# A change to a kernel

A Trainium2 kernel in raw Bass. Each change is traced through the code before it is run; then its result is given, and at the end why.

## The inputs

From the reference program:

~~~python
D_MODEL = 1024
BATCH = 1
SEQ = 256
DEPTH = 1
CTX_LEN = 256
GRID_W = 64
D_RNN = 1024
RNN_HEADS = 4
RNN_HEAD_DIM = D_RNN // RNN_HEADS
CONV_W = 4
LRU_C = 8.0
D_POOL = 1024
POOL_WINDOWS = (2, 4, 8, 16)
POOL_GROUP = D_POOL // len(POOL_WINDOWS)
IN_COLS = 2 * D_RNN + D_POOL + 2 * D_MODEL
N_EXPERTS = 32
TOP_K = 4
D_FF = 1024
SWIGLU_LIMIT = 7.0
SWIGLU_ALPHA = 1.702
EPS = 1e-6
kernel_name = 'hybrid_rglru_pool_moe_block'
_drawn_inputs = setup_inputs
def setup_inputs(seed: int = 0) -> dict:
    key = jax.random.key(seed)
    ks = iter(jax.random.split(key, 40))
    f32 = jnp.float32
    L = DEPTH
    def nrm(shape, scale):
        return jax.random.normal(next(ks), shape, f32) * scale
    def gain(shape):
        return 1.0 + 0.05 * jax.random.normal(next(ks), shape, f32)
    u = jax.random.uniform(next(ks), (L, 2, D_RNN), f32, minval=0.9, maxval=0.999)
    a0 = u ** (1.0 / LRU_C)
    lam = jnp.log(a0) - jnp.log1p(-a0)
    return {
        'x': nrm((BATCH, SEQ, D_MODEL), 1.0),
        'c': nrm((BATCH, D_MODEL), 1.0),
        'ctx': nrm((BATCH, CTX_LEN, D_MODEL), 1.0),
        'c_ctx': nrm((D_MODEL,), 1.0),
        'w_mod': nrm((L, D_MODEL, 6 * D_MODEL), 0.5 * D_MODEL ** -0.5),
        'b_mod': nrm((L, 6 * D_MODEL), 0.02),
        'norm_pre_mix': gain((L, D_MODEL)),
        'norm_post_mix': gain((L, D_MODEL)),
        'norm_pre_ffn': gain((L, D_MODEL)),
        'norm_post_ffn': gain((L, D_MODEL)),
        'w_in': nrm((L, D_MODEL, IN_COLS), D_MODEL ** -0.5),
        'conv_w': nrm((L, CONV_W, D_RNN), CONV_W ** -0.5),
        'conv_b': nrm((L, D_RNN), 0.02),
        'lru_wa': nrm((L, 2, RNN_HEADS, RNN_HEAD_DIM, RNN_HEAD_DIM), RNN_HEAD_DIM ** -0.5),
        'lru_ba': nrm((L, 2, D_RNN), 0.02),
        'lru_wx': nrm((L, 2, RNN_HEADS, RNN_HEAD_DIM, RNN_HEAD_DIM), RNN_HEAD_DIM ** -0.5),
        'lru_bx': nrm((L, 2, D_RNN), 0.02),
        'lru_lambda': lam,
        'pool_w': nrm((L, len(POOL_WINDOWS), POOL_GROUP, POOL_GROUP), POOL_GROUP ** -0.5),
        'pool_scale': 1.0 + 0.1 * jax.random.normal(next(ks), (L, D_POOL), f32),
        'w_rnn_proj': nrm((L, D_RNN, D_MODEL), D_RNN ** -0.5),
        'w_pool_proj': nrm((L, D_POOL, D_MODEL), D_POOL ** -0.5),
        'w_out': nrm((L, D_MODEL, D_MODEL), D_MODEL ** -0.5),
        'router_w': nrm((L, D_MODEL, N_EXPERTS), D_MODEL ** -0.5),
        'router_b': nrm((L, N_EXPERTS), 0.01),
        'exp_w1': nrm((L, N_EXPERTS, D_MODEL, 2 * D_FF), D_MODEL ** -0.5),
        'exp_b1': nrm((L, N_EXPERTS, 2 * D_FF), 0.02),
        'exp_w2': nrm((L, N_EXPERTS, D_FF, D_MODEL), D_FF ** -0.5),
        'exp_b2': nrm((L, N_EXPERTS, D_MODEL), 0.02),
    }
def setup_inputs(seed=0):
    import zlib
    import numpy as np
    out = dict(_drawn_inputs(seed))
    spreads = {}
    factors = {'norm_post_ffn': 4.13, 'lru_ba': 8.0, 'lru_bx': 8.0, 'exp_b1': 8.0, 'exp_b2': 8.0}
    for name, (base, spread) in spreads.items():
        noise = np.random.default_rng([zlib.crc32(name.encode()), seed]).standard_normal(out[name].shape)
        drawn = base * np.exp(spread * noise) if base else spread * noise
        out[name] = __import__('jax').numpy.asarray(drawn.astype(out[name].dtype))
    for name, factor in factors.items():
        out[name] = (out[name] * factor).astype(out[name].dtype)
    return out
~~~

## The kernel

This version passes the check below. Parts that the changes do not touch are left out, as marked.

~~~python
from contextlib import ExitStack
import numpy as np
import concourse.bass as bass
from concourse import mybir
F32 = mybir.dt.float32
I32 = mybir.dt.int32
U32 = mybir.dt.uint32
ALU = mybir.AluOpType
ACT = mybir.ActivationFunctionType
AX = mybir.AxisListType
ds = bass.ds
P = 128
D = 1024
KT = D // P
SEQ = 256
CTX = 256
TOK = CTX + SEQ
TT = SEQ // P
HEADS = 4
ROW = 64
ROWS = SEQ // ROW
PAD = 8
PROW = ROW + 2 * PAD
CONV = 4
E = 32
TOPK = 4
SLOTS = 64
MORE = 16
FILL = (3, 0, 1)
CPI = 6
FETCHED = 2
TWICE = 15
NP = E + 1
FIXED = NP - 2
LAST = (E - 2) * CPI
ITEMS = NP + MORE
EPS = 1e-6
LIMIT = 7.0
ALPHA = 1.702
CHUNK = 256
CW = KT * CHUNK
BANK = 512
HALF = 512
NSLOT = 18
ACC, TMP, WIN, UT, XC, M2, ROWS_AT = 0, 2, 6, 8, 10, 16, 17
RING_SLOTS = [12, 13, 14, 15]
RING = len(RING_SLOTS)
MOD_SLOTS = RING_SLOTS + [ACC, ACC + 1, TMP, TMP + 1]
OUT_SLOTS = [XC, XC + 1, ACC, ACC + 1]
PAIRS = [UT, WIN, TMP, TMP + 2, RING_SLOTS[2], RING_SLOTS[0], XC, ACC, M2]
WSLOTS = len(PAIRS)
RING_CHUNKS = 4 + 2 * HEADS + 4 + 12 + 1 + 8
GM_SLOTS = [ROWS_AT, M2, XC, XC + 1]
GM_AT = [0, 1, 0, 1, 0, 1, 0, 2, 3, 0, 2, 3, 0, 2, 3, 0]
GM_EARLY = 7
ROWS1 = [("c", 8), ("c_ctx", 8), ("norm_pre_mix", 8), ("norm_post_mix", 8), ("norm_pre_ffn", 8),
         ("norm_post_ffn", 8), ("b_mod", 48), ("conv_w", 32)]
ROWS2 = [("conv_b", 8), ("lru_ba", 16), ("lru_bx", 16), ("lru_lambda", 16), ("pool_scale", 8)]
COL = {}
for _rows, _base in ((ROWS1, 0), (ROWS2, P)):
    _at = _base
    for _name, _n in _rows:
        COL[_name] = _at
        _at += _n
NVEC = P + 64
# ... lines 66 to 79 left out
    return plan
def build(nc, I, out):
    ctx = ExitStack()
    with ctx:
        def sb(name, shape, dt=F32):
            return ctx.enter_context(nc.sbuf_tensor(name, shape, dt))
        def sem(name):
            return ctx.enter_context(nc.semaphore(name))
        arena = sb("arena", [P, NSLOT * CW])
        def slot(n, w=CW):
            return arena[:, n * CW:n * CW + w]
        vtokb = sb("vtokb", [P, 2048])
        x1b = sb("x1b", [P, 2048])
        temps = sb("temps", [P, 4096])
        RB_at = -(-nc.sbuf_base // 32) * 32
        RB = sb("RB", [P, 1408])
        hot = sb("hot", [P, 640])
        b2buf = sb("b2buf", [P, D])
        g2row = sb("g2row", [P, D])
        psum = [ctx.enter_context(nc.psum_tensor(f"bank{b}", [P, BANK], F32)) for b in range(8)]
        ident = sb("ident", [P, P])
        ones = sb("ones", [P, P])
        upper = sb("upper", [P, P])
        slotno = sb("slotno", [P, 512])
        ecol = sb("ecol", [P, 96])
        rcol = sb("rcol", [P, 96])
        jcol = sb("jcol", [P, 1])
        icnt = sb("icnt", [P, 4 * ROW])
        vstage = sb("vstage", [P, 2 * P])
        vecT = sb("vecT", [P, NVEC])
        modT = sb("modT", [P, 32])
        sT = sb("sT", [P, 32 * KT])
        small = sb("small", [P, 160])
        lamw = sb("lamw", [P, 8 * 16])
        amod = sb("amod", [P, 2 * KT])
        stat = sb("stat", [P, 32])
        b1r = sb("b1r", [P, HALF])
        bsel = sb("bsel", [P, 4 * SLOTS])
        rw = sb("rw", [P, KT * E])
        rb = sb("rb", [P, E])
        sh2T = sb("sh2T", [P, KT])
        tabE = sb("tabE", [1, ITEMS], I32)
        tabR = sb("tabR", [1, ITEMS], I32)
        more = sb("more", [1, 1], I32)
        rank = sb("rank", [P, TT * E])
        comb = sb("comb", [P, TT * E])
        xin = arena[:, XC * CW:(XC + 2) * CW].rearrange("p (t d) -> p t d", t=4)
        xc = arena[:, XC * CW:(XC + 2) * CW].rearrange("p (j t) -> p j t", j=KT)
        uT = arena[:, UT * CW:(UT + 2) * CW].rearrange("p (j t) -> p j t", j=KT)
        m1 = temps[:, 0:2048]
        m2 = slot(M2)
        ypT = temps[:, 2048:4096].rearrange("p (j t) -> p j t", j=KT)
        mgT = m1.rearrange("p (j t) -> p j t", j=KT)
        hT = vtokb[:, :].rearrange("p (j t) -> p j t", j=KT)
        gT = x1b[:, :].rearrange("p (j t) -> p j t", j=KT)
        x1 = x1b[:, :].rearrange("p (t d) -> p t d", t=TT)
        vtok = vtokb[:, :].rearrange("p (t d) -> p t d", t=TT)
        mG = temps[:, 2048:4096].rearrange("p (t d) -> p t d", t=TT)
        vT = temps[:, 0:2048].rearrange("p (j t) -> p j t", j=KT)
        scratch = slot(M2, D)
        modrow = temps[:, 0:HALF]
        iotaI = nc.alloc_sbuf_tensor_at("iotaI", [P, 512], I32, offset=RB_at)
        acc = [slot(ACC), slot(ACC + 1)]
        row = {"g1": slot(ROWS_AT, D), "sc2": arena[:, ROWS_AT * CW + D:(ROWS_AT + 1) * CW], "sh2": b2buf[:, :], "g2": g2row[:, :]}
        ACC_ROWS = [("g1", "sh2"), ("sc2", "g2")]
        o = WIN * CW
        GP = 2 * ROWS * PROW
        xpp = arena[:, o:o + 4 * GP].rearrange("p (g r q) -> p g r q", g=4, q=PROW)
        winA = arena[:, o + 4 * GP:o + 5 * GP].rearrange("p (r q) -> p r q", q=PROW)
        winB = arena[:, o + 5 * GP:o + 6 * GP].rearrange("p (r q) -> p r q", q=PROW)
        CP = CTX + CONV - 1
        xrp = RB[:, 0:4 * CP].rearrange("p (b s t) -> p b s t", b=2, s=2)
        def tmp(n):
            a = TMP * CW + n * 1024
            return arena[:, a:a + 1024].rearrange("p (j t) -> p j t", j=2)
        thr, thi, tnh, rt, amul, bb, hs = (tmp(n) for n in range(7))
        dec = thr
        brow = {g: arena[:, TMP * CW + n * D:TMP * CW + (n + 1) * D] for n, g in enumerate(("g1", "sh2", "sc2", "g2"))}
        nrow = {g: arena[:, TMP * CW + (n + 4) * D:TMP * CW + (n + 5) * D] for n, g in enumerate(("g1", "sc2", "g2"))}
        wpair = [arena[:, n * CW:(n + 2) * CW] for n in PAIRS]
        w1_at = [w.rearrange("p (r n) -> p r n", r=2) for w in wpair]
        w2_at = [w.rearrange("p (r n) -> p r n", r=4) for w in wpair]
        sh2rw = RB[:, 0:KT * E].rearrange("p (k e) -> p k e", k=KT)
        sh2sum = RB[:, KT * E:KT * E + E]
        lg = RB[:, 0:64].rearrange("p (t e) -> p t e", t=TT)
        mx = RB[:, 64:80].rearrange("p (t k) -> p t k", t=TT)
        ixf = RB[:, 80:96].rearrange("p (t k) -> p t k", t=TT)
        ew = RB[:, 96:104].rearrange("p (t k) -> p t k", t=TT)
        mask = RB[:, 128:192].rearrange("p (t e) -> p t e", t=TT)
        oh = RB[:, 192:448].rearrange("p (t k e) -> p t k e", t=TT, k=TOPK)
        ohw = RB[:, 448:704].rearrange("p (t k e) -> p t k e", t=TT, k=TOPK)
        cnt = RB[0:MORE, 704:736]
        ovr = RB[0:MORE, 736:832].rearrange("p (r e) -> p r e", r=3)
# ... lines 173 to 180 left out
        place = RB[0:MORE, 480:512]
        same = RB[0:MORE, 544:576]
        pick, away, back = (RB[0:MORE, 512 + n:513 + n] for n in range(3))
        ixu = sb("ixu", [P, 16], U32)
        b2s = b2buf[0:E, :]
        rank_v = rank[:, :].rearrange("p (t e) -> p t e", t=TT)
        comb_v = comb[:, :].rearrange("p (t e) -> p t e", t=TT)
        sel = hot[:, 0:128].rearrange("p (t c) -> p t c", t=TT)
        selw = hot[:, 128:384].rearrange("p (t c) -> p t c", t=TT)
        gt = hot[:, 384:640]
        xg = temps[:, 0:512].rearrange("p (h j c) -> p h j c", h=2, j=4)
        xgt = temps[:, 512:1024]
        actT = temps[:, 1024:1536].rearrange("p (h j c) -> p h j c", h=2, j=4)
        yS = temps[:, 1536:2048]
        glu, sg, lin, actf = (temps[:, 2048 + q * HALF:2560 + q * HALF] for q in range(4))
        mout = temps[:, 0:2048].rearrange("p (t d) -> p t d", t=TT)
        wo_w = [slot(n).rearrange("p (k n) -> p k n", k=2) for n in OUT_SLOTS]
        bselq = bsel[:, :].rearrange("p (q c) -> p q c", q=4)
        ring_landed = [sem(f"ring_landed{r}") for r in range(RING)]
        expert_landed = [sem(f"expert_landed{n}") for n in range(WSLOTS)]
        vecs_landed, tokens_landed, late_landed = sem("vecs_landed"), sem("tokens_landed"), sem("late_landed")
        xres_landed, b2_landed = sem("xres_landed"), sem("b2_landed")
        w_used = sem("w_used")
        mod_landed = [sem(f"mod_landed{n}") for n in range(KT)]
        gm_landed = [sem(f"gm_landed{q}") for q in range(4)]
        mod_used, mod_turned, gm_done, uT_act, uT_dve = (
            sem(n) for n in ("mod_used", "mod_turned", "gm_done", "uT_act", "uT_dve"))
        modrow_ready, coef_read, wo_landed, wo_done = (
            sem(n) for n in ("modrow_ready", "coef_read", "wo_landed", "wo_done"))
        mout_ready = sem("mout_ready")
        cnt_done, cnt_read = sem("cnt_done"), sem("cnt_read")
        ct_done, ct_read = sem("ct_done"), sem("ct_read")
        brow_landed, rows_ready = sem("brow_landed"), sem("rows_ready")
        sh2_turned, sh2_ready, rb_summed, w_ready, gather_half = (
            sem(n) for n in ("sh2_turned", "sh2_ready", "rb_summed", "w_ready", "gather_half"))
# ... lines 216 to 219 left out
        job_done = sem("job_done")
# ... lines 221 to 229 left out
        ssq2_ready, var2, root2, x1_ready, v_ready, ssq3_ready, var3, root3 = (
            sem(n) for n in ("ssq2_ready", "var2", "root2", "x1_ready", "v_ready", "ssq3_ready", "var3", "root3"))
# ... lines 232 to 242 left out
        number, reads = {}, {"A": 0, "V": 0}
# ... lines 244 to 250 left out
        JOBS = len(read_at)
        TAIL_BANK = {("rk", 0): 6, ("vt", 2): 0, ("vt", 3): 1, ("lg", 1): 7, ("rk", 1): 6}
        BANK_AFTER = {("rk", 0): ("vt", 1), ("lg", 1): ("lg", 0), ("rk", 1): ("rk", 0)}
        def bank_of(kind, n):
            return psum[TAIL_BANK.get((kind, n), 4 + number[kind, n] % 4)]
        def read_of(kind, n):
            reader, count = read_at[number[kind, n]]
            return (read_act if reader == "A" else read_dve), count
        def cols(w, c):
            return w[:, c * CHUNK:(c + 1) * CHUNK].rearrange("(k p) n -> p k n", p=P)
# ... lines 261 to 283 left out
        def chunk_of(kind, n):
            return slot(RING_SLOTS[chunk_no[kind, n] % RING])
        def chunk_used(n):
            kind, m = next(key for key, c in chunk_no.items() if c == n)
            if kind == "lru":
                return gates_done, m + 1
            if kind in ("xr", "pw"):
                m += {"xr": 1, "pw": 3}[kind]
            return job_done, number[kind, m] + 1
        NF = len(chunks)
        assert NF == RING_CHUNKS
        assert [chunk_no["rp", c] % RING for c in range(4)] == [1, 2, 3, 0]
        def place_of(i):
            return i if i <= TWICE else i - 1
        def place_done(q):
            return q if q < TWICE else q + 1
        def load_no(i, c):
            return (place_of(i) if isinstance(i, int) else E - 2) * CPI + c
        def slot_of(i, c):
            return load_no(i, c) % WSLOTS
        def landed_at(i, c):
            if isinstance(i, int):
                return 16 * (load_no(i, c) // WSLOTS + 1)
            return i * 16 + 16 * ((LAST + c) // WSLOTS + 1 - FIXED)
        def expert_src(e, c):
            if c < 4:
                return I["exp_w1"][0, ds(e, 1), c * 256:(c + 1) * 256, :].rearrange("a (p r) n -> p (a r) n", r=2)
            return I["exp_w2"][0, ds(e, 1), (c - 4) * 512:(c - 3) * 512, :].rearrange("a (p r) n -> p (a r) n", r=4)
        def load_vectors(eng, names):
            for name, n in names:
                src = I[name]
                while len(src.shape) > 1:
                    src = src.rearrange({2: "a b -> (a b)", 3: "a b c -> (a b c)"}[len(src.shape)])
                src = src.rearrange("(r q) -> r q", q=P)
                c = COL[name]
                o = c // P * P
                eng.dma_start(vstage[c - o:c - o + n, o:o + P], src).then_inc(vecs_landed, 16)
        def xrows(src):
            return src.broadcast_to([P, src.shape[-1]])
        block = ctx.enter_context(nc.Block())
        @block.sync
        def _(sp):
            def load_expert(q, e, c):
                s = (q * CPI + c) % WSLOTS
                sp.dma_start((w1_at if c < 4 else w2_at)[s], expert_src(e, c)).then_inc(expert_landed[s], 16)
# ... lines 329 to 331 left out
            for n, parts in enumerate(chunks):
# ... lines 333 to 351 left out
                if n == chunk_no["pp", 2]:
                    sp.wait_ge(job_done, number["mp", 3] + 1)
                    load_expert(0, 0, 0)
                if n == chunk_no["pp", 3]:
                    sp.wait_ge(job_done, number["pw", 3] + 1)
                    load_expert(0, 0, 1)
                if n == chunk_no["rp", 0]:
                    sp.wait_ge(job_done, number["rs", 7] + 1)
                    for c in range(4):
                        sp.dma_start(wo_w[c], I["w_out"][0, c * 256:(c + 1) * 256, :].rearrange(
                            "(k p) n -> p k n", p=P)).then_inc(wo_landed, 16)
            sp.wait_ge(rows_ready, 1)
            load_expert(0, 0, 2)
            load_expert(0, 0, 3)
            sp.wait_ge(*chunk_used(chunk_no["rp", 1]))
            sp.wait_ge(*chunk_used(chunk_no["rp", 2]))
            load_expert(0, 0, 4)
            sp.wait_ge(*chunk_used(chunk_no["rp", 3]))
            load_expert(0, 0, 5)
            sp.dma_start(x1, I["x"][0].rearrange("(t p) d -> p t d", p=P)).then_inc(xres_landed, 16)
            sp.wait_ge(wo_done, 2 * TT)
            load_expert(1, 1, 0)
            load_expert(1, 1, 1)
            sp.wait_ge(ssq3_ready, 2 * TT)
            sp.wait_ge(v_ready, TT)
            load_expert(1, 1, 2)
            sp.dma_start(b2s, I["exp_b2"][0]).then_inc(b2_landed, 16)
            for q in range(1, E - 1):
                if q == FETCHED:
                    sp.wait_ge(items_ready, 1)
                e = q if q < FETCHED else sp.value_load(tabE[0:1, q + (q > TWICE):q + (q > TWICE) + 1], min_val=0, max_val=E - 1)
                for c in range(CPI):
                    n = q * CPI + c - WSLOTS
                    if n >= 0:
                        sp.wait_ge(w_used, place_done(n // CPI) * CPI + n % CPI + 1)
                        load_expert(q, e, c)
            last_item = sp.value_load(more[0:1, 0:1], min_val=0, max_val=MORE - 1) + (NP - 1)
            with sp.Fori(NP - 1, last_item + 1) as i:
                e = sp.value_load(tabE[0:1, ds(i, 1)], min_val=0, max_val=E - 1)
                for c in range(CPI):
                    sp.wait_ge(w_used, (i - 1) * CPI + (c + 1))
                    load_expert(E - 2, e, c)
            for t in range(TT):
                for half in range(2):
                    r = slice(half * HALF, (half + 1) * HALF)
                    sp.wait_ge(out_ready, 2 * t + half + 1)
                    sp.dma_start(out[0, t * P:(t + 1) * P, r], x1[:, t, r]).then_inc(out_written, 16)
            sp.wait_ge(out_written, 16 * 2 * TT)
        @block.gpsimd
        def _(pool):
            g = nc.gpsimd
            chain = [0]
            def link(ins):
                chain[0] += 1
                ins.then_inc(pool_chain, 1)
                pool.wait_ge(pool_chain, chain[0])
# ... lines 408 to 439 left out
            def bias_rows_of(e):
                one = unit[:, ds(e, 1), :].rearrange("p a q -> p q a").broadcast_to([P, 4, SLOTS])
                g.tensor_copy(bselq, one).then_inc(bsel_ready, 1)
            bias_rows_of(0)
            for i in range(FIXED):
                pool.wait_ge(w_used, i * CPI + 1)
                if i + 1 < FETCHED:
                    bias_rows_of(i + 1)
# ... lines 448 to 452 left out
            with pool.Fori(FIXED, last_item) as i:
                pool.wait_ge(w_used, i * CPI + 1)
                bias_rows_of(pool.value_load(tabE[0:1, ds(i + 1, 1)], min_val=0, max_val=E - 1))
        @block.tensor
        def _(pe):
            mm = nc.tensor.matmul
            job = [0]
            def start_job(kind, n):
                m = job[0]
                if (kind, n) in TAIL_BANK:
                    if (kind, n) in BANK_AFTER:
                        pe.wait_ge(*read_of(*BANK_AFTER[kind, n]))
                    else:
                        pe.wait_ge(v_ready, 1)
                    return bank_of(kind, n)
                if m >= 4:
                    reader, count = read_at[m - 4]
                    pe.wait_ge(read_act if reader == "A" else read_dve, count)
                return psum[4 + m % 4]
            def end_job(ins):
                job[0] += 1
                ins.then_inc(job_done, 1)
            def arrive(kind, n):
                c = chunk_no[kind, n]
                pe.wait_ge(ring_landed[c % RING], landed[c])
                return chunk_of(kind, n)
            def wo(t, h, k0=0, k1=KT):
                for k in range(k0, k1):
                    last = mm(psum[2 * t + h][:, :], mgT[:, k, t * P:(t + 1) * P],
                              wo_w[k // 2][:, k % 2, h * HALF:(h + 1) * HALF], start=(k == 0), stop=(k == KT - 1))
                if k1 == KT:
                    last.then_inc(wo_done, 1)
            def fill(b, n):
                for _ in range(n):
                    mm(b[:, :], ones[:, :], slotno[:, :], start=True, stop=True)
            def first_bias():
                pe.wait_ge(late_landed, 16 * 6)
                pe.wait_ge(bsel_ready, 1)
                pe.wait_ge(*read_of("vt", 0))
                bank_read(4)
                bias_products()
            def bias_products():
                for q in range(4):
                    h = q % 2
                    r = slice(q * E, (q + 1) * E)
                    mm(psum[4 + q // 2][h * SLOTS:(h + 1) * SLOTS, :], bselq[r, q, :], b1r[r, :], start=True, stop=False)
            def bank_read(b):
                pe.wait_ge(*read_of(*max((key for key in number if bank_of(*key) is psum[b]), key=lambda key: number[key])))
            def mod_columns(k0, k1):
                if k0 == 0:
                    pe.wait_ge(silu_ready, 1)
                for k in range(k0, k1):
                    pe.wait_ge(mod_landed[k], 16)
                    for q in range(4):
                        last = mm(psum[0][32 * q:32 * q + 32, :], sT[:, 32 * k:32 * k + 32],
                                  slot(MOD_SLOTS[k])[:, q * HALF:(q + 1) * HALF], start=(k == 0), stop=(k == KT - 1))
                    last.then_inc(mod_used, 1)
            pe.wait_ge(consts_ready, 1)
            pe.wait_ge(vecs_landed, 16 * 13)
            for kind, n, _ in plan:
# ... lines 513 to 553 left out
                elif kind in ("xp", "gg", "mr", "mp", "rp", "pp"):
# ... lines 555 to 560 left out
                    if kind == "pp" and n == 0:
                        pe.wait_ge(read_act, read_at[number["pw", 3]][1])
                    w = arrive(kind, n).rearrange("p (k n) -> p k n", k=KT)
                    src = {"rp": gT, "pp": ypT}.get(kind, uT[:, :, CTX:TOK])
# ... lines 565 to 601 left out
                elif kind == "lg":
# ... lines 603 to 607 left out
                    for k in range(KT):
                        if k % 4 == 0:
                            pe.wait_ge(*read_of("vt", 2 * n + k // 4))
                        last = mm(b[:, 0:E], vT[:, k, n * P:(n + 1) * P], rw[:, k * E:(k + 1) * E],
                                  start=(k == 0), stop=(k == KT - 1))
# ... lines 613 to 624 left out
            def turn_weights():
                pe.wait_ge(comb_ready, 1)
                pe.wait_ge(*read_of("vt", 2))
                for t in range(TT):
                    last = nc.tensor.transpose(psum[0][0:E, t * P:(t + 1) * P], comb_v[:, t, :], ident[:, :])
                last.then_inc(ct_done, 1)
            def first_gather():
                pe.wait_ge(v_ready, TT)
                pe.wait_ge(sel_ready, 1)
                for q in range(2):
                    r = slice(q * 256, (q + 1) * 256)
                    if q:
                        pe.wait_ge(cnt_read, 1)
                    for t in range(TT):
                        for h in range(2):
                            last = mm(psum[3 - q][h * SLOTS:(h + 1) * SLOTS, r], sel[:, t, :],
                                      vtok[:, t, h * HALF + q * 256:h * HALF + (q + 1) * 256], start=(t == 0), stop=(t == TT - 1))
                    last.then_inc(gather_half, 1)
            def first_turn(q):
                pe.wait_ge(xgt_ready, q + 1)
                if q:
                    bank_read(7)
                for j in range(2 * q, 2 * q + 2):
                    last = nc.tensor.transpose(psum[1 + 6 * q][:, j * P:(j + 1) * P], xgt[:, q * 256 + j % 2:q * 256 + 256:2], ident[:, :])
                last.then_inc(xT_done, 1)
            def gather(n):
                pe.wait_ge(sel_ready, n + 1)
                b = psum[6]
                for t in range(TT):
                    for h in range(2):
                        last = mm(b[h * SLOTS:(h + 1) * SLOTS, :], sel[:, t, :], vtok[:, t, h * HALF:(h + 1) * HALF],
                                  start=(t == 0), stop=(t == TT - 1))
                last.then_inc(gather_done, 1)
            def turn_tokens(n):
                pe.wait_ge(xgt_ready, n + 2)
                b = psum[4]
                for j in range(4):
                    last = nc.tensor.transpose(b[:, j * P:(j + 1) * P], xgt[:, j // 2 * 256 + j % 2:j // 2 * 256 + 256:2], ident[:, :])
                last.then_inc(xT_done, 1)
# ... lines 664 to 678 left out
            def second_map(i):
                for c in range(2):
                    s = slot_of(i, 4 + c)
                    pe.wait_ge(expert_landed[s], landed_at(i, 4 + c))
                    for r in range(4):
                        for h in range(2):
                            last = mm(psum[6][h * SLOTS:(h + 1) * SLOTS, :], actT[:, c, r, :],
                                      w2_at[s][:, r, h * HALF:(h + 1) * HALF], start=(c == 0 and r == 0), stop=(c == 1 and r == 3))
                    last.then_inc(w_used, 1)
            def scatter(n):
                pe.wait_ge(gt_ready, n + 1)
                pe.wait_ge(y_ready, n + 1)
                for t in range(TT):
                    for h in range(2):
                        r = slice(h * SLOTS, (h + 1) * SLOTS)
                        last = mm(psum[2 * t + h][:, :], gt[r, t * P:(t + 1) * P], yS[r, :],
                                  start=False, stop=False, skip_group_check=True)
                    last.then_inc(scatter_done, 1)
            def turn_table():
                pe.wait_ge(table_ready, 1)
                bank_read(7)
                for q in range(2):
                    last = mm(psum[7][0:1, q * MORE:(q + 1) * MORE], tabf[:, q:q + 1], ident[0:MORE, 0:MORE],
                              start=True, stop=True)
                last.then_inc(table_done, 1)
            def bias_rows():
                pe.wait_ge(ct_read, 1)
                pe.wait_ge(cnt_read, 1)
                pe.wait_ge(b2_landed, 16)
                for t in range(TT):
                    for half in range(2):
                        mm(psum[2 * t + half][:, :], combT[:, t * P:(t + 1) * P], b2s[:, half * 512:(half + 1) * 512],
                           start=True, stop=False, skip_group_check=True)
# ... lines 712 to 741 left out
            first_gather()
            pe.wait_ge(*read_of("vt", 3))
            first_turn(0)
            first_turn(1)
# ... lines 746 to 754 left out
        def _(act):
# ... lines 756 to 758 left out
            def link(ins):
                chain[0] += 1
                ins.then_inc(act_chain, 1)
                act.wait_ge(act_chain, chain[0])
            def job_of(kind, n):
                act.wait_ge(job_done, number[kind, n] + 1)
                return bank_of(kind, n)
            act.wait_ge(read_dve, 1)
# ... lines 767 to 776 left out
            for q in range(4):
                act.dma_start(b1r[q * E:(q + 1) * E, :], I["exp_b1"][0][:, q * HALF:(q + 1) * HALF]).then_inc(late_landed, 16)
            act.dma_start(rw[:, :].rearrange("p (k e) -> p k e", k=KT),
                          I["router_w"][0].rearrange("(k p) e -> p k e", p=P)).then_inc(late_landed, 16)
# ... lines 781 to 785 left out
            for k in range(1, KT, 2):
                act.wait_ge(read_act, read_at[number["xt", k]][1])
                for s in range(2):
                    m = 1 - s
# ... lines 790 to 794 left out
            def take_xr(j):
                b = job_of("xr", j)
                if j >= 2:
                    act.wait_ge(conv_done, j - 1)
                a.activation(xrp[:, j % 2, :, 2:2 + CTX], b[:, :].rearrange("p (s t) -> p s t", s=2),
                             ACT.Copy).then_inc(read_act, 1)
# ... lines 801 to 831 left out
            for c in range(4):
                b = job_of("gg", c)
                a.activation(x1b[:, c * 512:(c + 1) * 512], b[:, :], ACT.Copy).then_inc(read_act, 1)
            act.wait_ge(read_act, read_at[number["gg", 3]][1])
            a.activation(x1b[:, :], x1b[:, :], ACT.Gelu_apprx_tanh).then_inc(gelu_ready, 1)
            for kind, dst in (("mr", m1), ("mp", m2)):
                if kind == "mp":
# ... lines 839 to 849 left out
            for n in range(8):
                b = job_of("rs", n)
                r = row[ACC_ROWS[n // 4][n % 4 // 2]]
                a.activation(r[:, n % 2 * HALF:(n % 2 + 1) * HALF], b[:, :], ACT.Copy).then_inc(read_act, 1)
            a.activation(stat[:, 16:18], ones[:, 0:2], ACT.Sqrt).then_inc(act_warm, 1)
            act.wait_ge(act_warm, 1)
# ... lines 856 to 859 left out
            def square_mix(t, h):
                act.wait_ge(wo_done, 2 * t + h + 1)
                a.activation(scratch[:, h * HALF:(h + 1) * HALF], psum[2 * t + h][:, :], ACT.Square, scale=0.5,
                             accum_out=small[:, 64 + 2 * t + h:65 + 2 * t + h]).then_inc(ssq2_ready, 1)
                act.wait_ge(ssq2_ready, 2 * t + h + 1)
            def roots(t):
                act.wait_ge(var2, t + 1)
                a.activation(stat[:, 16 + t:17 + t], stat[:, 14 + t:15 + t], ACT.Sqrt).then_inc(root2, 1)
                for h in range(2):
                    n = 2 * t + h
                    act.wait_ge(x1_ready, n + 1)
                    a.activation(scratch[:, h * HALF:(h + 1) * HALF], x1[:, t, h * HALF:(h + 1) * HALF], ACT.Square,
                                 accum_out=small[:, 68 + n:69 + n]).then_inc(ssq3_ready, 1)
                    act.wait_ge(ssq3_ready, n + 1)
                act.wait_ge(var3, t + 1)
                a.activation(stat[:, 24 + t:25 + t], stat[:, 22 + t:23 + t], ACT.Sqrt).then_inc(root3, 1)
            def take_turned(t):
                for q in range(2):
                    b = job_of("vt", 2 * t + q)
                    a.activation(vT[:, 4 * q:4 * q + 4, t * P:(t + 1) * P], b[:, :].rearrange("p (j t) -> p j t", j=4),
                                 ACT.Copy).then_inc(read_act, 1)
# ... lines 881 to 892 left out
            def take_first():
                for q in range(2):
                    r = slice(q * 256, (q + 1) * 256)
                    act.wait_ge(gather_half, q + 1)
                    a.activation(xgt[:, r], psum[3 - q][:, r], ACT.Copy).then_inc(xgt_ready, 1)
                for q in range(2):
                    act.wait_ge(xT_done, q + 1)
                    a.activation(xg[:, :, 2 * q:2 * q + 2, :], psum[1 + 6 * q][:, q * 256:(q + 1) * 256].rearrange(
                        "p (j h c) -> p h j c", j=2, h=2), ACT.Copy).then_inc(xg_ready, 1)
            def take_tokens(n):
                act.wait_ge(gather_done, n)
                b = psum[6]
                a.activation(xgt, b[:, :], ACT.Copy).then_inc(xgt_ready, 1)
                act.wait_ge(xT_done, n + 2)
                b = psum[4]
                a.activation(xg, b[:, :].rearrange("p (j h c) -> p h j c", j=4, h=2), ACT.Copy).then_inc(xg_ready, 1)
            def item(i, last=False):
                act.wait_ge(glu_ready, i + 1)
                a.activation(sg, glu, ACT.Sigmoid, scale=ALPHA).then_inc(sig_ready, 1)
                if not last:
                    take_tokens(i + 1)
                act.wait_ge(spread_done, i + 1)
                a.activation(gt, psum[5][:, 0:SEQ], ACT.Copy).then_inc(gt_ready, 1)
                if last:
                    a.activation(small[:, 40:42], ones[:, 0:2], ACT.Sqrt).then_inc(act_warm, 1)
                act.wait_ge(w_used, i * CPI + CPI)
                a.activation(yS, psum[6][:, :], ACT.Copy).then_inc(y_ready, 1)
            take_first()
            for i in range(FIXED):
                item(i)
            act.wait_ge(items_ready, 1)
            last_item = act.value_load(more[0:1, 0:1], min_val=0, max_val=MORE - 1) + (NP - 1)
            with act.Fori(FIXED, last_item) as i:
                item(i)
            item(last_item, last=True)
            def square_out(t, half):
                act.wait_ge(scatter_done, last_item * 2 + (t + 1))
                if half == 0:
                    act.wait_ge(mout_ready, t + 1)
                n = 2 * half + t
                a.activation(glu, psum[2 * t + half][:, :], ACT.Square,
                             accum_out=small[:, 32 + n:33 + n]).then_inc(ssq4_ready, 1)
                act.wait_ge(ssq4_ready, 2 * t + (1 if half else 2))
            def root_out(t):
                act.wait_ge(var4, t + 1)
                a.activation(small[:, 40 + t:41 + t], small[:, 38 + t:39 + t], ACT.Sqrt).then_inc(root4, 1)
            act.wait_ge(act_warm, 2)
            square_out(0, 1)
            square_out(0, 0)
            root_out(0)
            square_out(1, 1)
            square_out(1, 0)
            root_out(1)
        @block.vector
        def _(dve):
            v = nc.vector
            chain = [0]
            def link(ins):
                chain[0] += 1
                ins.then_inc(dve_chain, 1)
                dve.wait_ge(dve_chain, chain[0])
            def job_of(kind, n):
                dve.wait_ge(job_done, number[kind, n] + 1)
                return bank_of(kind, n)
            def col(name, n=0, w=1):
                return vecT[:, COL[name] + n:COL[name] + n + w]
# ... lines 959 to 962 left out
            L = lambda n: lamw[:, 16 * n:16 * n + 16]
# ... lines 964 to 1015 left out
            def conv(j):
                dve.wait_ge(read_act, read_at[number["xr", j]][1])
                o = xc[:, j, :].rearrange("p (s t) -> p s t", s=2)
                x = xrp[:, j % 2]
                link(v.tensor_scalar(o, x[:, :, 0:CTX], col("conv_w", j), col("conv_b", j), ALU.mult, ALU.add))
                for w in range(1, CONV):
                    ins = v.scalar_tensor_tensor(o, x[:, :, w:w + CTX], col("conv_w", w * KT + j), o,
                                                 ALU.mult, ALU.add)
                    if w < CONV - 1:
                        link(ins)
                ins.then_inc(conv_done, 1)
            def mod_product(n):
                k, h, q = n // 2, n % 2, GM_AT[n]
                dve.wait_ge(gm_landed[q], 16 * GM_AT[:n + 1].count(q))
                w, s_k = slot(GM_SLOTS[q]), sT[:, 32 * k:32 * k + 1]
                if k == 0:
                    v.tensor_scalar(acc[h], w, s_k, None, ALU.mult).then_inc(gm_done, 1)
                else:
                    dve.wait_ge(gm_done, n - 1)
                    v.scalar_tensor_tensor(acc[h], w, s_k, acc[h], ALU.mult, ALU.add).then_inc(gm_done, 1)
# ... lines 1036 to 1081 left out
            for gi in range(4):
                dve.wait_ge(read_act, read_at[number["xp", gi]][1])
                x = xpp[:, gi]
                p, q = winA, winB
# ... lines 1086 to 1103 left out
            dve.wait_ge(gelu_ready, 1)
            v.tensor_tensor(x1b[:, :], vtokb[:, :], x1b[:, :], ALU.mult).then_inc(yrnn_ready, 1)
            dve.wait_ge(read_act, read_at[number["rs", 7]][1])
            dve.wait_ge(brow_landed, 16 * 7)
            for g in ("g1", "sh2", "sc2", "g2"):
# ... lines 1109 to 1114 left out
            for c in range(4):
                r = slice(c * 512, (c + 1) * 512)
                if c == 0:
                    dve.wait_ge(read_act, read_at[number["mp", 3]][1])
                b = job_of("pp", c)
                v.scalar_tensor_tensor(m2[:, r], m2[:, r], 1.0, b[:, :], ALU.add, ALU.mult).then_inc(read_dve, 1)
# ... lines 1121 to 1125 left out
            for c in range(4):
                r = slice(c * 512, (c + 1) * 512)
                b = job_of("rp", c)
                v.scalar_tensor_tensor(m1[:, r], m1[:, r], 1.0, b[:, :], ALU.add, ALU.mult).then_inc(read_dve, 1)
                dve.wait_ge(read_dve, read_at[number["rp", c]][1])
                v.tensor_tensor(m1[:, r], m1[:, r], m2[:, r], ALU.add).then_inc(merged_ready, 1)
            dve.wait_ge(rb_summed, 1)
            v.tensor_tensor(rb[:, :], rb[:, :], psum[3][:, 0:E], ALU.add).then_inc(rb_summed, 1)
            def one_hot(e, r):
                for t in range(TT):
                    ins = v.tensor_scalar(sel[:, t, :], slotno[:, ds(r * 128, SLOTS)], rank[:, ds(e + t * E, 1)], None,
                                          ALU.is_equal)
                ins.then_inc(sel_ready, 1)
            def weighted(e, r):
                for t in range(TT):
                    ins = v.tensor_scalar(selw[:, t, :], slotno[:, ds(r * 128, 128)], rank[:, ds(e + t * E, 1)],
                                          comb[:, ds(e + t * E, 1)], ALU.is_equal, ALU.mult)
                ins.then_inc(selw_ready, 1)
            ib = ecol[:, 0:E].rearrange("p (k e) -> p k e", k=1).broadcast_to([P, TOPK, E])
            def mix_half(t, h):
                dve.wait_ge(ssq2_ready, 2 * t + h + 1)
                r = slice(h * HALF, (h + 1) * HALF)
                return v.tensor_tensor(mG[:, t, r], psum[2 * t + h][:, :], row["g1"][:, r], ALU.mult)
            def tokens_of(t):
# ... lines 1150 to 1156 left out
                for h in range(2):
                    r = slice(h * HALF, (h + 1) * HALF)
                    v.scalar_tensor_tensor(x1[:, t, r], mG[:, t, r], stat[:, 18 + t:19 + t], x1[:, t, r],
                                           ALU.mult, ALU.add).then_inc(x1_ready, 1)
                for h in range(2):
                    r = slice(h * HALF, (h + 1) * HALF)
                    dve.wait_ge(x1_ready, 2 * t + h + 1)
                    if h:
                        dve.wait_ge(ssq3_ready, 2 * t + 2)
                        s0, s1 = (small[:, 68 + 2 * t + q:69 + 2 * t + q] for q in range(2))
                        link(v.tensor_tensor(stat[:, 20 + t:21 + t], s0, s1, ALU.add))
                        v.tensor_scalar(stat[:, 22 + t:23 + t], stat[:, 20 + t:21 + t], 1.0 / D, EPS, ALU.mult, ALU.add).then_inc(var3, 1)
                    v.tensor_tensor(mG[:, t, r], x1[:, t, r], row["sc2"][:, r], ALU.mult).then_inc(w_ready, 1)
                dve.wait_ge(root3, t + 1)
                link(v.reciprocal(stat[:, 26 + t:27 + t], stat[:, 24 + t:25 + t]))
# ... lines 1172 to 1174 left out
            def route(t):
                b = job_of("lg", t)
                dve.wait_ge(rb_summed, 2)
                v.scalar_tensor_tensor(lg[:, t, :], b[:, 0:E], stat[:, 26 + t:27 + t], rb[:, :],
                                       ALU.mult, ALU.add).then_inc(read_dve, 1)
                dve.wait_ge(read_dve, read_at[number["lg", t]][1])
                link(v.max(mx[:, t, :], lg[:, t, :]))
                link(v.max_index(ixu[:, 8 * t:8 * t + 8], mx[:, t, :], lg[:, t, :]))
# ... lines 1183 to 1187 left out
            def take_rank(t):
                b = job_of("rk", t)
                dve.wait_ge(mask_ready, t + 1)
                ins = v.scalar_tensor_tensor(rank_v[:, t, :], b[:, 0:E], 1.0, mask[:, t, :], ALU.add, ALU.mult)
                ins.then_inc(read_dve, 1)
                dve.wait_ge(*((read_dve, read_at[number["rk", t]][1])))
            mix_half(0, 0)
            tokens_of(0)
# ... lines 1196 to 1255 left out
            STEPS = 2
            def item(i, last=False):
                def step(ins, n):
                    ins.then_inc(dve_chain, 1)
                    dve.wait_ge(dve_chain, i * STEPS + (base + n))
                if not last:
# ... lines 1262 to 1272 left out
                    one_hot(e1, r1)
                dve.wait_ge(w_used, i * CPI + 4)
                v.tensor_scalar(glu, psum[4][:, :], LIMIT, None, ALU.min).then_inc(glu_ready, 1)
                step(v.tensor_scalar(lin, psum[5][:, :], LIMIT, -LIMIT, ALU.min, ALU.max), 1)
                dve.wait_ge(glu_ready, i + 1)
                dve.wait_ge(sig_ready, i + 1)
                step(v.tensor_tensor(sg, glu, sg, ALU.mult), 2)
                v.scalar_tensor_tensor(actf, lin, 1.0, sg, ALU.add, ALU.mult).then_inc(act_ready, 1)
                dve.wait_ge(actT_done, i + 1)
                v.tensor_copy(actT, psum[7][:, :].rearrange("p (j h c) -> p h j c", j=4, h=2)).then_inc(actT_ready, 1)
                if not last:
                    dve.wait_ge(spread_done, i + 1)
# ... lines 1285 to 1293 left out
            def then(ins):
                tail[0] += 1
                ins.then_inc(tail_chain, 1)
                dve.wait_ge(tail_chain, tail[0])
            def mout_half(t, half):
                if half:
                    dve.wait_ge(ssq4_ready, 2 * t + 1)
                else:
                    dve.wait_ge(scatter_done, last_item * 2 + (t + 1))
                r = slice(half * HALF, (half + 1) * HALF)
                return v.tensor_tensor(mout[:, t, r], psum[2 * t + half][:, :], row["g2"][:, r], ALU.mult)
            def variance(t):
                dve.wait_ge(ssq4_ready, 2 * t + 2)
                then(v.tensor_tensor(small[:, 36 + t:37 + t], small[:, 32 + t:33 + t], small[:, 34 + t:35 + t], ALU.add))
                v.tensor_scalar(small[:, 38 + t:39 + t], small[:, 36 + t:37 + t], 1.0 / D, EPS, ALU.mult, ALU.add).then_inc(var4, 1)
            def output(t):
                dve.wait_ge(root4, t + 1)
                then(v.reciprocal(small[:, 42 + t:43 + t], small[:, 40 + t:41 + t]))
                for half in range(2):
                    r = slice(half * HALF, (half + 1) * HALF)
                    v.scalar_tensor_tensor(x1[:, t, r], mout[:, t, r], small[:, 42 + t:43 + t], x1[:, t, r],
                                           ALU.mult, ALU.add).then_inc(out_ready, 1)
            mout_half(0, 0).then_inc(mout_ready, 1)
            then(mout_half(0, 1))
            variance(0)
            mout_half(1, 0).then_inc(mout_ready, 1)
            then(mout_half(1, 1))
            dve.wait_ge(mout_ready, TT)
            output(0)
            variance(1)
            output(1)
_INS = ["x", "c", "ctx", "c_ctx", "w_mod", "b_mod", "norm_pre_mix", "norm_post_mix", "norm_pre_ffn",
# ... lines 1326 to 1328 left out
def kernel(**inputs):
# ... lines 1330 to 1333 left out
    for name in _INS:
        a = np.ascontiguousarray(inputs[name])
        arrays[f"in_{name}"] = a
        aps[name] = nc.dram_tensor(f"in_{name}", a.shape, mybir.dt.from_np(a.dtype), kind="ExternalInput").ap()
    out = nc.dram_tensor("out", (1, SEQ, D), F32, kind="ExternalOutput").ap()
# ... lines 1339 to 1342 left out
~~~

## The check

Each version is built for the chip and then run in the instruction-level simulator with its race detector on. The run must end, and the outputs must be finite and agree with the reference within bounds. A version can fail by a data race, a semaphore race, a deadlock, NaN or inf, wrong values, a read of memory that it has not written, or a refusal by the build. The simulator fills memory that was never written with NaN and refuses most reads of bytes that still belong to an earlier tile.

## Change 1, to the kernel above

~~~diff
--- before.py
+++ after.py
@@ -48,7 +48,7 @@
 MOD_SLOTS = RING_SLOTS + [ACC, ACC + 1, TMP, TMP + 1]
 OUT_SLOTS = [XC, XC + 1, ACC, ACC + 1]
 PAIRS = [UT, WIN, TMP, TMP + 2, RING_SLOTS[2], RING_SLOTS[0], XC, ACC, M2]
-WSLOTS = len(PAIRS)
+WSLOTS = len(PAIRS) + 1
 RING_CHUNKS = 4 + 2 * HEADS + 4 + 12 + 1 + 8
 GM_SLOTS = [ROWS_AT, M2, XC, XC + 1]
 GM_AT = [0, 1, 0, 1, 0, 1, 0, 2, 3, 0, 2, 3, 0, 2, 3, 0]
@@ -89,8 +89,9 @@
         def slot(n, w=CW):
             return arena[:, n * CW:n * CW + w]
         vtokb = sb("vtokb", [P, 2048])
-        x1b = sb("x1b", [P, 2048])
-        temps = sb("temps", [P, 4096])
+        region = sb("region", [P, 6656])
+        x1b = region[:, 0:2048]
+        temps = region[:, 4096:6656]
         RB_at = -(-nc.sbuf_base // 32) * 32
         RB = sb("RB", [P, 1408])
         hot = sb("hot", [P, 640])
@@ -105,7 +106,7 @@
         rcol = sb("rcol", [P, 96])
         jcol = sb("jcol", [P, 1])
         icnt = sb("icnt", [P, 4 * ROW])
-        vstage = sb("vstage", [P, 2 * P])
+        vstage = hot[:, 0:2 * P]
         vecT = sb("vecT", [P, NVEC])
         modT = sb("modT", [P, 32])
         sT = sb("sT", [P, 32 * KT])
@@ -128,13 +129,13 @@
         uT = arena[:, UT * CW:(UT + 2) * CW].rearrange("p (j t) -> p j t", j=KT)
         m1 = temps[:, 0:2048]
         m2 = slot(M2)
-        ypT = temps[:, 2048:4096].rearrange("p (j t) -> p j t", j=KT)
+        ypT = region[:, 2048:4096].rearrange("p (j t) -> p j t", j=KT)
         mgT = m1.rearrange("p (j t) -> p j t", j=KT)
         hT = vtokb[:, :].rearrange("p (j t) -> p j t", j=KT)
         gT = x1b[:, :].rearrange("p (j t) -> p j t", j=KT)
         x1 = x1b[:, :].rearrange("p (t d) -> p t d", t=TT)
         vtok = vtokb[:, :].rearrange("p (t d) -> p t d", t=TT)
-        mG = temps[:, 2048:4096].rearrange("p (t d) -> p t d", t=TT)
+        mG = region[:, 2048:4096].rearrange("p (t d) -> p t d", t=TT)
         vT = temps[:, 0:2048].rearrange("p (j t) -> p j t", j=KT)
         scratch = slot(M2, D)
         modrow = temps[:, 0:HALF]
@@ -157,6 +158,7 @@
         brow = {g: arena[:, TMP * CW + n * D:TMP * CW + (n + 1) * D] for n, g in enumerate(("g1", "sh2", "sc2", "g2"))}
         nrow = {g: arena[:, TMP * CW + (n + 4) * D:TMP * CW + (n + 5) * D] for n, g in enumerate(("g1", "sc2", "g2"))}
         wpair = [arena[:, n * CW:(n + 2) * CW] for n in PAIRS]
+        wpair.append(region[:, 0:4096])
         w1_at = [w.rearrange("p (r n) -> p r n", r=2) for w in wpair]
         w2_at = [w.rearrange("p (r n) -> p r n", r=4) for w in wpair]
         sh2rw = RB[:, 0:KT * E].rearrange("p (k e) -> p k e", k=KT)
@@ -190,16 +192,18 @@
         gt = hot[:, 384:640]
         xg = temps[:, 0:512].rearrange("p (h j c) -> p h j c", h=2, j=4)
         xgt = temps[:, 512:1024]
-        actT = temps[:, 1024:1536].rearrange("p (h j c) -> p h j c", h=2, j=4)
-        yS = temps[:, 1536:2048]
-        glu, sg, lin, actf = (temps[:, 2048 + q * HALF:2560 + q * HALF] for q in range(4))
-        mout = temps[:, 0:2048].rearrange("p (t d) -> p t d", t=TT)
+        yS = xgt
+        glu, sg, lin = (temps[:, 1024 + q * HALF:1536 + q * HALF] for q in range(3))
+        actT = glu.rearrange("p (h j c) -> p h j c", h=2, j=4)
+        actf = lin
+        mout = region[:, 2048:4096].rearrange("p (t d) -> p t d", t=TT)
         wo_w = [slot(n).rearrange("p (k n) -> p k n", k=2) for n in OUT_SLOTS]
         bselq = bsel[:, :].rearrange("p (q c) -> p q c", q=4)
         ring_landed = [sem(f"ring_landed{r}") for r in range(RING)]
         expert_landed = [sem(f"expert_landed{n}") for n in range(WSLOTS)]
         vecs_landed, tokens_landed, late_landed = sem("vecs_landed"), sem("tokens_landed"), sem("late_landed")
         xres_landed, b2_landed = sem("xres_landed"), sem("b2_landed")
+        x1_stored, x1_back = sem("x1_stored"), sem("x1_back")
         w_used = sem("w_used")
         mod_landed = [sem(f"mod_landed{n}") for n in range(KT)]
         gm_landed = [sem(f"gm_landed{q}") for q in range(4)]
@@ -372,10 +376,16 @@
             sp.wait_ge(wo_done, 2 * TT)
             load_expert(1, 1, 0)
             load_expert(1, 1, 1)
+            for t in range(TT):
+                sp.wait_ge(x1_ready, 2 * t + 2)
+                sp.dma_start(out[0, t * P:(t + 1) * P, :], x1[:, t, :]).then_inc(x1_stored, 16)
             sp.wait_ge(ssq3_ready, 2 * TT)
             sp.wait_ge(v_ready, TT)
             load_expert(1, 1, 2)
             sp.dma_start(b2s, I["exp_b2"][0]).then_inc(b2_landed, 16)
+            sp.wait_ge(job_done, number["vt", 3] + 1)
+            sp.wait_ge(x1_stored, 16 * TT)
+            load_expert(1, 1, 3)
             for q in range(1, E - 1):
                 if q == FETCHED:
                     sp.wait_ge(items_ready, 1)
@@ -391,6 +401,10 @@
                 for c in range(CPI):
                     sp.wait_ge(w_used, (i - 1) * CPI + (c + 1))
                     load_expert(E - 2, e, c)
+            n = (E - 2) * CPI - 1
+            assert n % WSLOTS == WSLOTS - 1
+            sp.wait_ge(w_used, place_done(n // CPI) * CPI + n % CPI + 1)
+            sp.dma_start(x1, out[0].rearrange("(t p) d -> p t d", p=P)).then_inc(x1_back, 16)
             for t in range(TT):
                 for half in range(2):
                     r = slice(half * HALF, (half + 1) * HALF)
@@ -930,7 +944,7 @@
                 if half == 0:
                     act.wait_ge(mout_ready, t + 1)
                 n = 2 * half + t
-                a.activation(glu, psum[2 * t + half][:, :], ACT.Square,
+                a.activation(sg, psum[2 * t + half][:, :], ACT.Square,
                              accum_out=small[:, 32 + n:33 + n]).then_inc(ssq4_ready, 1)
                 act.wait_ge(ssq4_ready, 2 * t + (1 if half else 2))
             def root_out(t):
@@ -1307,6 +1321,7 @@
                 then(v.tensor_tensor(small[:, 36 + t:37 + t], small[:, 32 + t:33 + t], small[:, 34 + t:35 + t], ALU.add))
                 v.tensor_scalar(small[:, 38 + t:39 + t], small[:, 36 + t:37 + t], 1.0 / D, EPS, ALU.mult, ALU.add).then_inc(var4, 1)
             def output(t):
+                dve.wait_ge(x1_back, 16)
                 dve.wait_ge(root4, t + 1)
                 then(v.reciprocal(small[:, 42 + t:43 + t], small[:, 40 + t:41 + t]))
                 for half in range(2):
~~~

### Trace

1. The diff, in order.
 - `WSLOTS` goes from 9 to 10.
 - `x1b` and `temps` become views of `region` [P, 6656]: x1b at 0:2048, temps at 4096:6656 (2560 wide).
 - `vstage` becomes `hot[:, 0:256]`.
 - `ypT` and `mG` become region 2048:4096.
 - `wpair` gains region 0:4096 as slot 9.
 - `yS` = `xgt`; glu, sg, lin sit at temps 1024, 1536, 2048; `actT` = glu; `actf` = lin; `mout` = region 2048:4096.
 - New semaphores are `x1_stored`, `x1_back` and, with `WSLOTS` at 10, a tenth `expert_landed`.
 - Sync stores x1 into `out`, then issues `load_expert(1, 1, 3)`.
 - After its dynamic loop Sync reloads x1.
 - `square_out` writes sg; `output` waits `x1_back`.

2. Space, in bytes per partition: arena 147456, vtokb 8192, region 26624, RB 5632, hot 2560, b2buf and g2row 8192 give 198656. ident, ones, upper 1536; slotno 2048; ecol, rcol 768; jcol 32; icnt 1024: 204064. vecT 768, modT 128, sT 1024, small 640, lamw 512, amod 64, stat 128: 207328. b1r 2048, bsel 1024, rw 1024, rb 128, sh2T 32: 211584. tabE, tabR, more about 480; rank, comb 512; ixu 64: 212640. The Trainium skill's SBUF page puts usable space near 208 KiB, 212992. Growth is 2048 − 1024 = 1024 bytes. It fits by about 350 bytes if the left-out lines hold only views; those lines cannot be checked. `RB_at` is taken after region; the bytes before it are all multiples of 32.

3. Is the ring consistent with ten slots? Loads 0 to 8 (item 0 c 0–5, item 1 c 0–2) keep slots 0 to 8. Load 9 (q=1, c=3) goes to slot 9 by hand. In the loop n = 6q+c−10, so q=1, c=3 gives −1 and is skipped; c=4 gives n=0, waits `w_used` ≥ 1, slot 0. No load is doubled or missed. Middle, q=16, c=0: load 96, slot 6, n=86, n//6=14, wait 14·6+2+1=87. That is load 86's own release. For n=90, place 15 gives `place_done` 16 and waits 97, after the second use. That closes.

4. End of the ring: q=30 issues loads 180 to 185 into slots 0 to 5. For i=31, `landed_at` = 496 + 16·(18+1−31) = 304 = 16·19; slot 0 has loads 0, 10, ..., 180, nineteen of them. The quotient is 18 for every c, and each further dynamic load adds 16. Place 29 belongs to item 30; its c=5 is load 179, slot 9: 16·(17+1)=288, and loads 9 to 179 are eighteen. Counts agree.

5. Can load 9 overwrite a live x1 or mG? x1 writers finish at `x1_ready` 2 and 4, which Sync waits for before the two stores. Readers of x1 are those stores (`x1_stored` ≥ 32), the ScalarE squares (`ssq3_ready` ≥ 4), and VectorE's product into mG, upstream of v. Readers of mG are VectorE's x1 update (`x1_ready` ≥ 4), the v computation (`v_ready` ≥ 2) and, judging by `w_ready`, the vt transposes, covered by `job_done, number["vt", 3] + 1`. Part of `tokens_of` is left out, but these waits cover each reader that the printed lines imply. gT and ypT are older, consumed before the wo products.

6. Could the extra waits deadlock? Sync has already loaded xres, slots 0 to 7 and everything that wo needs before `x1_ready`. The vt jobs need w and ident, no later Sync load; `b2s` is issued before the vt wait. `x1_ready` needs xres and the wo products, no later Sync load. No cycle appears.

7. Reload: n=179, assertion 179 % 10 = 9 holds. The wait is 30·6+5+1=186, the end of item 30, the last user of slot 9; later items use slots 0 to 5 only. `out` was completely stored at `x1_stored` 32 and is not written in between. The final writes to `out` follow `out_ready`, whose producers follow `x1_back` ≥ 16, so the DRAM read is ordered too. A DMA completion value of 16 means that all data landed, as the Trainium skill's DMA page says.

8. mout in region 2048:4096: the first write waits for `scatter_done` of the last item, long after load 179 was read. It is disjoint from the x1 reload. VectorE writes it and reads it after `mout_ready` and the tail chain.

9. actT on glu: before actT is written, the VectorE product has completed (`step(..., 2)`), ScalarE's sigmoid has completed (`sig_ready`), and `actT_done` is met. The next glu write waits `w_used` ≥ (i+1)·6+4, beyond the 6i+6 that ends `second_map(i)`, actT's reader. Ordered.

10. actf on lin: `scalar_tensor_tensor(actf, lin, 1.0, sg)` reads and writes identical addresses, element by element, fp32. `step(..., 1)` has completed lin. The next lin write follows `dve.wait_ge(actT_done, i + 1)`, so TensorE has read actf.

11. yS on xgt, first direction: in item i `take_tokens(i+1)` fills xgt, waits `xT_done` i+3 (two early increments plus i+1), then yS is written. Item 0: `xT_done` ≥ 3 is the turn of item 1. The tokens are already turned; xg has its own bytes.

12. Second direction: `take_tokens(i+2)` overwrites yS(i). It waits `gather_done` i+2. Is `scatter(i)` before `gather(i+2)` on TensorE? The calling order is left out. Both second_map(i) and gather(i+2) write psum[6], which ScalarE reads in between as yS; `gather` itself prints only `sel_ready`, and the only printed wait on `y_ready` is in `scatter(i)`. The bank's reuse points to scatter(i) coming first. Matmuls complete in program order by the Trainium skill's TensorE page, so `gather_done` then covers the reads. For the last item no xgt write follows, and its yS write follows the whole of second_map, as before.

13. glu and sg now cover part of vT (temps 0:2048). vT's readers are the lg products, which feed rank, sel and the first gather; glu is written only after `first_map(0)`. Ordered by data. lin at 2048:2560 is within 2560. No printed view exceeds temps.

14. vstage in hot: vectors are loaded and transposed at the start; sel, selw and gt are written after routing, behind those transposes. Whether a left-out line uses hot early is not visible. Slices of views work as slices of tensors.

15. `square_out` into sg: sg's last reader, the VectorE product, precedes the last scatter. The square waits chain the repeated writes.

16. Weighing: no fault is found in the printed lines. The riskiest access is ScalarE's write of xgt over yS, held by `act.wait_ge(gather_done, n)` behind scatter's `y_ready` wait; next is load 9 over x1 and mG, closed by `x1_stored`, `v_ready` and the vt wait. What remains is the tight space and the unseen calling order. The forecast is a pass.

Verdict before the run: it passes the check (chance of passing: 84 in 100).

### Result

The version passed the check. It also gave the right result on a Trainium2 chip.

## Why change 1 passed

A near version was refused by the build:

~~~text
AssertionError: ran out of SBUF while allocating tensor tabR (dt.int32[1, 49]); need 196B, have 28B (base=229316, top=229344)
  line 1354, in kernel: build(nc, aps, out)
  line 123, in build: tabR = sb("tabR", [1, ITEMS], I32)
  line 85, in sb: return ctx.enter_context(nc.sbuf_tensor(name, shape, dt))
~~~

From that version to this one:

~~~diff
--- before.py
+++ after.py
@@ -107,5 +107,5 @@
         jcol = sb("jcol", [P, 1])
         icnt = sb("icnt", [P, 4 * ROW])
-        vstage = sb("vstage", [P, 2 * P])
+        vstage = hot[:, 0:2 * P]
         vecT = sb("vecT", [P, NVEC])
         modT = sb("modT", [P, 32])
~~~

The change comes closest to breaking on SBUF space. `region = sb("region", [P, 6656])` takes 26624 bytes per partition where `x1b` and `temps` took 24576, so it adds 2048. `vstage = hot[:, 0:2 * P]` gives back 1024 by placing the staging rows in `hot`.

The near version differs only by `vstage = sb("vstage", [P, 2 * P])`. Its build stopped at `tabR`: base=229316, top=229344, 28 bytes free, 196 needed. With `vstage` folded, the base there is 1024 lower, likely 228292. `tabR`, `more`, `rank`, `comb` and `ixu` then add 776 bytes and end near 229068, some 276 below the top, or less with padding. The limit itself comes from the message; it agrees with the SBUF page's 224 KiB active size, less 32 bytes.

The fold is also sound in time. `pe.wait_ge(vecs_landed, 16 * 13)` puts the vector loads before TensorE's plan, and the 13 names in `ROWS1` and `ROWS2` match it. `sel` and `selw` are written only after routing, whose values descend from those vectors. Early uses of `hot` in left-out lines cannot be seen.

The trace in hindsight. The forecast was right. Step 2 decided it, and its near-full sum is where the near version broke: 212640 plus 1024 passes about 208 KiB.

Step 2 is false in "It fits by about 350 bytes". From the message's base the unpadded margin is 229344 − 229068 = 276, and less with padding.

The ring counts recount correctly: load 9 in slot 9, waits 87, 97 and 186, landed values 304 and 288.

Step 12 inferred `scatter(i)` before `gather(i+2)` from bank reuse. Step 5 inferred the `mG` readers, and step 14 left early uses of `hot` open. The pass settles the space, and found no race on these accesses in the simulator; the chip run was right in its result.

To carry over. When a change grows one SBUF tensor in a nearly full kernel, add up every allocation in bytes, including the small ones made last. For each tensor folded into another to pay for the growth, check in both directions that the last reader of the one comes no later than the next write of the other.
